# A change to a kernel

A Trainium2 kernel in Tile. Each change is traced through the code before it is run; then its result is given, and at the end why.

## The inputs

From the reference program:

~~~python
D_MODEL = 1024
BATCH = 1
SEQ = 512
DEPTH = 2
N_MIXERS = 2
N_GLA = (DEPTH + 1) // 2
N_MLA = DEPTH // 2
EPS = 1e-6
GLA_HEADS = 4
GLA_DK = D_MODEL // 2 // GLA_HEADS
GLA_DV = D_MODEL // GLA_HEADS
GLA_GATE_RANK = 16
GLA_TAU = 16.0
GLA_CHUNK = 64
MLA_HEADS = 8
MLA_NOPE = 128
MLA_ROPE = 64
MLA_VDIM = 128
MLA_Q_RANK = 384
MLA_KV_RANK = 256
ROPE_THETA = 10000.0
Q_BLOCK = 128
D_FF = -(-8 * D_MODEL // (3 * 256)) * 256
DEPTH_2 = 1
POOL_WIDTH = D_MODEL // 2
POOL_GROUPS = 4
POOL_GROUP_WIDTH = POOL_WIDTH // POOL_GROUPS
POOL_WINDOWS = (2, 4, 8, 16)
CONV_WIDTH = D_MODEL // 2
CONV_KERNEL = 31
N_BRANCHES = 2
IN_WIDTH = POOL_WIDTH + 2 * CONV_WIDTH + N_BRANCHES * D_MODEL
PEER_HEADS = 8
PEER_KEY_DIM = 256
PEER_HALF_DIM = PEER_KEY_DIM // 2
N_KEYS = 128
N_EXPERTS = N_KEYS * N_KEYS
PEER_TOPK_HALF = 16
PEER_TOPK = 16
PEER_CHUNK = 128
N_MOD = 6
_drawn_inputs = setup_inputs
def setup_inputs(seed=0):
    out = dict(first_inputs(seed))
    for name, value in second_inputs(seed + 1).items():
        if name != "x":
            out[name + "_2"] = value
    return out
def setup_inputs(seed=0):
    import zlib
    import numpy as np
    out = dict(_drawn_inputs(seed))
    spreads = {}
    factors = {'norm_mix': 2.87,
     'norm_ffn': 2.754,
     'gla_g_out': 4.477,
     'mla_g_q': 8.0,
     'mla_g_kv': 8.0,
     'final_norm': 2.723,
     'ada_b_2': 5.742,
     'norm1_g_2': 4.989,
     'b_in_2': 34.98,
     'pool_scale_2': 6.468,
     'dw_bias_2': 64.0,
     'conv_ln_g_2': 46.677,
     'conv_ln_b_2': 64.0,
     'norm2_g_2': 19.119}
    for name, (base, spread) in spreads.items():
        noise = np.random.default_rng([zlib.crc32(name.encode()), seed]).standard_normal(out[name].shape)
        drawn = base * np.exp(spread * noise) if base else spread * noise
        out[name] = __import__('jax').numpy.asarray(drawn.astype(out[name].dtype))
    for name, factor in factors.items():
        out[name] = (out[name] * factor).astype(out[name].dtype)
    return out
~~~

## The kernel

This version passes the check below. Parts that the changes do not touch are left out, as marked.

~~~python
from contextlib import ExitStack
import numpy as np
import concourse.bass as bass
import concourse.tile as tile
from concourse import mybir
from concourse._compat import with_exitstack
F32 = mybir.dt.float32
# ... lines 8 to 13 stand in the diff
DRAM = bass.MemoryType.DRAM
P = 128
S = 512
D = 1024
KD = 8
NT = 4
# ... lines 20 to 22 left out
UB = 16
GLA_H = 4
MLA_H = 8
LEVELS = (64, 32, 16, 8, 4, 2, 1)
WINDOWS = (2, 4, 8, 16)
# ... lines 28 to 33 stand in the diff
    return np.arange(a, a + P)
def _blocks():
    seq = []
    def mat(name, layer, rows, cols):
        for k in range(rows):
            seq.append((name, layer, k, cols))
    glr = np.full(P, -1)
    glr[:16] = 3072 + np.arange(16)
    mat("gla_w_in", 0, KD, glr)
# ... lines 43 to 54 stand in the diff
        for half in range(2):
            for i in range(half * 11, half * 11 + 11):
                mat("ffn_w_in", layer, KD, _r(i * P))
                mat("ffn_w_in", layer, KD, _r(DFF + i * P))
            for n in range(8):
# ... lines 60 to 66 stand in the diff
    mat("mla_w_in", 0, KD, np.concatenate([e + 1, e, e + 1, e]))
    for h in range(MLA_H):
        mat("mla_w_kv_up", 0, 2, _r(h * 256))
    seq.extend([("pad",)] * ((-len(seq)) % 4))
    for half in range(2):
# ... lines 72 to 110 left out
VOFF = {}
_o = 0
for _n, _k in _VECS:
    VOFF[_n] = _o
    _o += _k
NV = _o
C_ID, C_IO, C_CM, C_PR, C_FR, C_SG = 0, 128, 256, 384, 448, 449
NC_ = 450
@with_exitstack
def block_kernel(ctx, tc, x_in, wst, vec, cst, gmask, smask, pos, ada1, ada2, wgate, keys, ust, vex, out):
    nc = tc.nc
    V, A_, T_, G_, SP = nc.vector, nc.scalar, nc.tensor, nc.gpsimd, nc.sync
    const = ctx.enter_context(tc.tile_pool(name="const", bufs=1))
    keep = ctx.enter_context(tc.tile_pool(name="keep", bufs=1))
# ... lines 125 to 130 stand in the diff
    vt = const.tile([P, NV], F32, name="vt")
    SP.dma_start(vt, vec)
    ct = const.tile([P, NC_], F32, name="ct")
    SP.dma_start(ct, cst)
    ident = ct[:, C_ID:C_ID + P]
# ... lines 136 to 138 left out
    def vc(name, i, n=1):
        return vt[:, VOFF[name] + i:VOFF[name] + i + n]
    x = [keep.tile([P, S], F32, name=f"x{k}") for k in range(KD)]
    hh = [keep.tile([P, S], F32R, name=f"hh{k}") for k in range(KD)]
    hl = [keep.tile([P, S], F32R, name=f"hl{k}") for k in range(KD)]
# ... lines 144 to 146 left out
    def split(hi, lo, src):
        A_.copy(hi, src)
        V.tensor_sub(lo, src, hi.bitcast(F32))
    def blk(name, n=1):
        while SEQ[state["i"]][0] == "pad":
            state["i"] += 1
        i = state["i"]
        assert SEQ[i][0] == name, (SEQ[i], name)
# ... lines 155 to 161 stand in the diff
            split(whi, wlo, raw)
            state["u"], state["hi"], state["lo"] = u, whi, wlo
        state["i"] = i + n
        s = slice(o * P, (o + n) * P)
        return state["hi"][:, s], state["lo"][:, s]
    def mm3(out_, wh, wl, ah, al, first, last):
        T_.matmul(out_, wh, ah, start=first, stop=False)
        T_.matmul(out_, wh, al, start=False, stop=False)
        T_.matmul(out_, wl, ah, start=False, stop=last)
    def proj(name, ah, al, tag="mm"):
        p = bank(tag)
        n = len(ah)
        for k in range(n):
            wh, wl = blk(name)
            mm3(p, wh, wl, ah[k], al[k], k == 0, k == n - 1)
        return p
    def silu_c(name, l):
        s = sm.tile([P, KD], F32, name=f"sc{l}", bufs=1)
        A_.activation(s, vc(name, 0, KD), AF.Silu)
# ... lines 181 to 200 stand in the diff
        V.scalar_tensor_tensor(o, sc_, 1.0, g, op0=ALU.add, op1=ALU.mult)
        return o
    def rsqrt(src, n, mul, tag):
        v = sm.tile([P, 16], F32, tag=f"rv{tag}", name="rv")[:, :n]
        i = sm.tile([P, 16], I32, tag=f"ri{tag}", name="ri")[:, :n]
        y = sm.tile([P, 16], F32, tag=f"ry{tag}", name="ry")[:, :n]
        t = sm.tile([P, 16], F32, tag=f"rt{tag}", name="rt")[:, :n]
        V.tensor_scalar(v, src, mul, EPS, op0=ALU.mult, op1=ALU.add)
        V.tensor_single_scalar(i, v.bitcast(I32), 1, op=ALU.logical_shift_right)
        V.tensor_scalar(y.bitcast(I32), i, -1.0, float(0x5f3759df), op0=ALU.mult, op1=ALU.add)
        V.tensor_scalar(v, v, -0.5, None, op0=ALU.mult)
        for _ in range(3):
            V.tensor_mul(t, y, y)
            V.tensor_mul(t, t, v)
            V.scalar_tensor_tensor(y, t, 1.5, y, op0=ALU.add, op1=ALU.mult)
        return y
    def colsums(p, col, sqs):
        for c in range(NT):
            for i, s in enumerate(sqs):
                T_.matmul(p[:, col + c:col + c + 1], s[:, c * P:(c + 1) * P], ones,
                          start=i == 0, stop=i == len(sqs) - 1)
    def bcast(y, col):
        p = bank("acc")
        for c in range(NT):
            T_.transpose(p[:, c * P:(c + 1) * P], y[:, col + c:col + c + 1].to_broadcast([P, P]), ident)
        return p
    class Sq:
        def __init__(self, pool, tag):
            self.pool, self.tag, self.n = pool, tag, 0
            self.acc = None
        def add(self, src, scale=None, last=False):
            s = self.pool.tile([P, S], F32, tag=f"sq{self.tag}", bufs=2, name="sq")
            kw = {} if scale is None else {"scale": scale}
            A_.activation(s, src, AF.Square, **kw)
            if self.acc is None:
                self.acc = s
                self.parts = [s]
            elif last:
                self.parts = [self.acc, s]
            else:
                if self.n == 1:
                    a = self.pool.tile([P, S], F32, tag=f"sa{self.tag}", bufs=1, name="sa")
                    V.tensor_add(a, self.acc, s)
                    self.acc = a
                else:
                    V.tensor_add(self.acc, self.acc, s)
                self.parts = [self.acc]
# ... lines 248 to 254 stand in the diff
                                   op0=ALU.add, op1=ALU.subtract)
    def norm_mod(sq, gain, shift):
        p = bank("acc")
        colsums(p, 0, sq.parts)
        modulated(bcast(rsqrt(p[:, :NT], NT, 1.0 / D, "n"), 0), gain, shift)
# ... lines 260 to 290 stand in the diff
            A_.activation(az, az, AF.Exp, scale=-1.0)
# ... lines 292 to 312 stand in the diff
                    s = slice(c * P, (c + 1) * P)
# ... lines 314 to 405 stand in the diff
                for i in range(11):
                    p = proj("ffn_w_in", hh, hl)
                    s = fp.tile([P, S], F32, tag="s", bufs=2, name="s")
                    A_.activation(s, p, AF.Silu)
                    p = proj("ffn_w_in", hh, hl)
                    V.tensor_mul(s, s, p)
                    a = fp.tile([P, S], F32R, name=f"fh{i}")
                    c = fp.tile([P, S], F32R, name=f"fl{i}")
# ... lines 414 to 432 stand in the diff
        SP.dma_start(posi, pos.to_broadcast([P, S]))
        ang = mp.tile([P, S], F32, tag="m1", name="ang")
        V.tensor_copy(ang, posi)
        V.tensor_scalar(ang, ang, ct[:, C_FR:C_FR + 1], None, op0=ALU.mult)
        cosT = mp.tile([P, S], F32, name="cosT")
        sinT = mp.tile([P, S], F32, name="sinT")
        MAGIC = 12582912.0
        tp = 2.0 * np.pi
        parts = []
        r_ = tp
        for _ in range(5):
# ... lines 444 to 449 left out
        V.tensor_scalar(tq, tq, MAGIC, 2048.0, op0=ALU.subtract, op1=ALU.mult)
# ... lines 451 to 454 left out
        V.tensor_scalar(tw, tw, MAGIC, None, op0=ALU.subtract)
        V.scalar_tensor_tensor(ang, tw, -parts[0], ang, op0=ALU.mult, op1=ALU.add)
        for i in range(1, 5):
            V.scalar_tensor_tensor(ang, tq, -parts[i], ang, op0=ALU.mult, op1=ALU.add)
            V.scalar_tensor_tensor(ang, tw, -parts[i], ang, op0=ALU.mult, op1=ALU.add)
        PI = 3.1415925
        V.tensor_scalar(ang, ang, PI, -PI, op0=ALU.min, op1=ALU.max)
        A_.activation(sinT, ang, AF.Sin)
        V.tensor_scalar(sinT, sinT, ct[:, C_SG:C_SG + 1], None, op0=ALU.mult)
        V.tensor_scalar(tw, ang, float(np.pi / 2), None, op0=ALU.add)
        V.tensor_scalar(tq, tw, float(np.pi), -tp, op0=ALU.is_gt, op1=ALU.mult)
# ... lines 466 to 505 stand in the diff
        vn = [mp.tile([P, 1024], F32, name=f"mv{c}") for c in range(NT)]
        for half in range(2):
            pv = [bank("acc") for _ in range(NT)]
            for k in range(2):
# ... lines 510 to 533 stand in the diff
                po = bank("acc")
                for qb in range(NT):
                    n = (qb + 1) * P
                    qs = slice(qb * P, (qb + 1) * P)
                    sc = bank("mm")
                    T_.matmul(sc[:, :n], qn[:, qs], kn[h][:, :n], start=True, stop=False)
                    T_.matmul(sc[:, :n], qr[rr, qs], kr[rr, :n], start=False, stop=True)
                    V.tensor_add(sc[:, qs], sc[:, qs], cm)
# ... lines 542 to 573 stand in the diff
        if n == KD - 1:
            p = bank("acc")
            colsums(p, 0, sq.parts)
            colsums(p, NT, sg.parts)
    r1 = rsqrt(p[:, :NT], NT, 1.0 / D, "n")
    m2 = sm.tile([P, NT], F32, name="m2", bufs=1)
# ... lines 580 to 585 stand in the diff
    modulated(bcast(r2, 0), gains(2, 0, vc("norm1_g_2", 0, KD)), mods[2][:, 0:KD])
    with tc.tile_pool(name="b2", bufs=1) as bp:
        PADC = TAPS - 1
        glu = []
        for n in range(4):
            p = proj("w_in_2", hh, hl)
            t = bp.tile([P, PADC + S], F32, name=f"glu{n}")
            V.memset(t[:, :PADC], 0.0)
            A_.activation(t[:, PADC:], p, AF.Identity, bias=vc("b_in_2", 4 + n))
            glu.append(t)
# ... lines 596 to 609 stand in the diff
            while sh < w:
                nx = bp.tile([P, 16 + S], F32, tag="pq", bufs=2, name="pq")
# ... lines 612 to 618 stand in the diff
            V.tensor_sub(mean[:, :16], e, pt[:, 16:32])
            a = bp.tile([P, S], F32R, name=f"ph{g}")
            c = bp.tile([P, S], F32R, name=f"pl{g}")
            split(a, c, mean)
            ph_.append(a)
            pl_.append(c)
        sg = []
        for n in range(16):
            p = proj("w_in_2", hh, hl)
# ... lines 628 to 647 stand in the diff
            p = proj("pool_up_2", ph_, pl_)
            V.tensor_mul(sg[n], sg[n], p)
        p = bank("acc")
        colsums(p, 0, yc)
# ... lines 652 to 658 stand in the diff
        p = bank("acc")
        colsums(p, 0, s3.parts)
# ... lines 661 to 667 stand in the diff
        for n in range(8):
            p = proj("conv_out_2", ph_, pl_)
# ... lines 670 to 681 stand in the diff
        IT = [pp.tile([P, S], F32, name=f"it{i}") for i in range(3)]
        gd = dr.tile([S // TS, P, P, TS], F32, name="gd")
        with tc.tile_pool(name="sel", bufs=1) as sp:
            VV = [sp.tile([P, PH, 2, 16], F32, name=f"vv{c}") for c in range(NT)]
            II = [sp.tile([P, PH, 2, 16], U32, name=f"ii{c}") for c in range(NT)]
            TOP = [sp.tile([P, PH, 16], F32, name=f"top{c}") for c in range(NT)]
            PO = [sp.tile([P, PH, 16], U32, name=f"po{c}") for c in range(NT)]
            for h in range(PH):
# ... lines 690 to 695 left out
                for c in range(NT):
# ... lines 697 to 700 left out
                    for half in range(2):
                        s = p[:, half * P:(half + 1) * P]
                        v_, i_ = VV[c][:, h, half, :], II[c][:, h, half, :]
# ... lines 704 to 720 left out
            for c in range(NT):
                cs = slice(c * P, (c + 1) * P)
# ... lines 723 to 752 left out
            for s in range(S // TS):
# ... lines 754 to 769 left out
                SP.dma_start(gd[s], sg_)
        with tc.tile_pool(name="exp", bufs=1) as ep:
            for g in range(P // GJ):
                Wh, Wl = [], []
                for j2 in range(g * GJ // 2, (g + 1) * GJ // 2):
# ... lines 775 to 781 stand in the diff
                    split(uh, ul, raw)
                    for jj in range(2):
                        p = bank("mm")
                        for k in range(KD):
                            o = (jj * KD + k) * P
                            mm3(p, uh[:, o:o + P], ul[:, o:o + P], hh[k], hl[k], k == 0, k == KD - 1)
# ... lines 788 to 791 left out
                        wh = ep.tile([P, S], F32R, tag="wh_", bufs=12, name="wh_")
                        wl = ep.tile([P, S], F32R, tag="wl_", bufs=12, name="wl_")
                        split(wh, wl, a)
                        Wh.append(wh)
                        Wl.append(wl)
# ... lines 797 to 803 stand in the diff
                        vh = wp.tile([P, 2048], F32R, tag="whi", name="whi")
                        vl = wp.tile([P, 2048], F32R, tag="wlo", name="wlo")
                        split(vh, vl, raw)
                        for j in range(4):
                            for dd in range(4):
                                o = j * 512 + dd * P
                                i = j4 * 4 + j
# ... lines 811 to 817 stand in the diff
    colsums(p, 0, sq.parts)
    rs = bcast(rsqrt(p[:, :NT], NT, 1.0 / D, "n"), 0)
    for k in range(KD):
        V.scalar_tensor_tensor(x[k], x[k], vc("final_g_2", k), rs, op0=ALU.mult, op1=ALU.mult)
        SP.dma_start(out[k * P:(k + 1) * P, :], x[k])
# ... lines 823 to 842 left out
def _constants():
    c = np.zeros((P, NC_), np.float32)
    i = np.arange(P)
    c[:, C_ID:C_ID + P] = np.eye(P)
    c[:, C_IO:C_IO + P] = i
    c[:, C_CM:C_CM + P] = np.where(i[None, :] <= i[:, None], 0.0, -1.0e30)
    for g, w in enumerate(WINDOWS):
# ... lines 850 to 856 stand in the diff
    gm[:, 7] = np.eye(P)
    sm = np.ones((P, S), np.float32)
    sm[:, ::P] = 0.0
    return c, gm, sm
def kernel(**inputs):
# ... lines 862 to 865 left out
    cst, gm, smk = _constants()
# ... lines 867 to 884 left out
    args = [nc.dram_tensor(k, v.shape, mybir.dt.from_np(v.dtype), kind="ExternalInput").ap()
            for k, v in arrays.items()]
    args.append(nc.dram_tensor("out_0_dram", (D, S), F32, kind="ExternalOutput").ap())
# ... lines 888 to 892 left out
~~~

## The check

Each version is built for the chip and then run in the instruction-level simulator with its race detector on. The run must end, and the outputs must be finite and agree with the reference within bounds. A version can fail by a data race, a semaphore race, a deadlock, NaN or inf, wrong values, a read of memory that it has not written, or a refusal by the build. The simulator fills memory that was never written with NaN and refuses most reads of bytes that still belong to an earlier tile. Tile gives a tile its slot at its first write; tiles of one tag take their slots in the order in which the code first writes them, while other ready work may be reordered; a deadlock over slots is found when the kernel is built.

## Change 1, to the kernel above

~~~diff
--- before.py
+++ after.py
@@ -8,6 +8,7 @@
 F32R = mybir.dt.float32r
 I32 = mybir.dt.int32
 U32 = mybir.dt.uint32
+U8 = mybir.dt.uint8
 AF = mybir.ActivationFunctionType
 ALU = mybir.AluOpType
 PSUM = bass.MemoryType.PSUM
@@ -28,6 +29,7 @@
 TAPS = 31
 PH = 8
 GJ = 8
+RAW = 2
 JG = 4
 TS = 32
 def _r(a):
@@ -43,12 +45,12 @@
     for h in range(GLA_H):
         mat("gla_w_in", 0, KD, _r(h * P))
         mat("gla_w_in", 0, KD, _r(512 + h * P))
-    for n in range(8):
-        mat("gla_w_in", 0, KD, _r(2048 + n * P))
     for half in range(2):
         for k in range(KD):
             for c in range(4):
                 seq.append(("gla_w_in", 0, k, _r(1024 + half * 512 + c * P)))
+        for n in range(4):
+            mat("gla_w_in", 0, KD, _r(2048 + (half * 4 + n) * P))
     for n in range(8):
         mat("gla_w_out", 0, KD, _r(n * P))
     def ffn(layer):
@@ -60,7 +62,7 @@
                 for k in range(half * 11, half * 11 + 11):
                     seq.append(("ffn_w_out", layer, k, _r(n * P)))
     ffn(0)
-    for n in range(5):
+    for n in (3, 4, 0, 1, 2):
         mat("mla_w_in", 0, KD, _r(n * P))
     e = 640 + 2 * np.arange(32)
     mat("mla_w_in", 0, KD, np.concatenate([e, e + 1, e, e + 1]))
@@ -125,6 +127,8 @@
     wp = ctx.enter_context(tc.tile_pool(name="wp", bufs=2))
     sm = ctx.enter_context(tc.tile_pool(name="sm", bufs=2))
     ps = ctx.enter_context(tc.tile_pool(name="ps", bufs=1, space=PSUM))
+    main = ExitStack()
+    mn = main.enter_context(tc.tile_pool(name="mn", bufs=1))
     dr = ctx.enter_context(tc.tile_pool(name="dr", bufs=1, space=DRAM))
     def bank(tag="mm"):
         return ps.tile([P, S], F32, tag=tag, bufs=4, name=tag)
@@ -155,7 +159,7 @@
         u, o = divmod(i, UB)
         assert o + n <= UB
         if state.get("u") != u:
-            raw = wp.tile([P, UB * P], F32, tag="raw", bufs=3, name="raw")
+            raw = wp.tile([P, UB * P], F32, tag="raw", bufs=RAW, name="raw")
             SP.dma_start(raw, wst[u])
             whi = wp.tile([P, UB * P], F32R, tag="whi", name="whi")
             wlo = wp.tile([P, UB * P], F32R, tag="wlo", name="wlo")
@@ -181,20 +185,28 @@
         return s
     def ada(l, w, sc, bias, pieces=range(6)):
         for p in pieces:
-            acc = wp.tile([P, D], F32, tag="acc", bufs=1, name="acc")
-            for k2 in range(KD // 2):
-                raw = wp.tile([P, 2, D], F32, tag="raw", bufs=3, name="raw")
-                SP.dma_start(raw, w[k2 * 2 * P:(k2 + 1) * 2 * P, p * D:(p + 1) * D].rearrange("(k p) n -> p k n", p=P))
-                for i in range(2):
-                    k = 2 * k2 + i
-                    if k == 0:
-                        V.tensor_scalar(acc, raw[:, i], sc[:, 0:1], None, op0=ALU.mult)
-                    else:
-                        V.scalar_tensor_tensor(acc, raw[:, i], sc[:, k:k + 1], acc, op0=ALU.mult, op1=ALU.add)
+            acc = mn.tile([P, D], F32, tag="acc", bufs=1, name="acc")
+            for k in range(KD):
+                raw = mn.tile([P, D], F32, tag="araw", bufs=2, name="araw")
+                SP.dma_start(raw, w[k * P:(k + 1) * P, p * D:(p + 1) * D])
+                if k == 0:
+                    V.tensor_scalar(acc, raw, sc[:, 0:1], None, op0=ALU.mult)
+                else:
+                    V.scalar_tensor_tensor(acc, raw, sc[:, k:k + 1], acc, op0=ALU.mult, op1=ALU.add)
+                if k < KD - 1:
+                    yield
             pm = bank("acc")
             for n in range(8):
                 T_.matmul(pm[:, n:n + 1], acc[:, n * P:(n + 1) * P], ones, start=True, stop=True)
             V.tensor_add(mods[l][:, p * 8:(p + 1) * 8], pm[:, :8], bias[:, p * 8:(p + 1) * 8])
+            yield
+    side = {"g": iter(())}
+    def step(n=1):
+        for _ in range(n):
+            next(side["g"], None)
+    def rest():
+        for _ in side["g"]:
+            pass
     def gains(l, which, g):
         o = sca[:, (l * 2 + which) * KD:(l * 2 + which + 1) * KD]
         sc_ = mods[l][:, (1 + 3 * which) * KD:(2 + 3 * which) * KD]
@@ -248,7 +260,7 @@
             self.n += 1
     def modulated(rs, gain, shift):
         for k in range(KD):
-            t = sm.tile([P, S], F32, tag="tmp", bufs=2, name="tmp")
+            t = mn.tile([P, S], F32, tag="tmp", bufs=2, name="tmp")
             V.scalar_tensor_tensor(t, x[k], gain[:, k:k + 1], rs, op0=ALU.mult, op1=ALU.mult)
             A_.activation(hh[k], t, AF.Identity, bias=shift[:, k:k + 1])
             V.scalar_tensor_tensor(hl[k], t, shift[:, k:k + 1], hh[k].bitcast(F32),
@@ -260,31 +272,30 @@
     def residual(n, p, gate):
         V.scalar_tensor_tensor(x[n], p, gate[:, n:n + 1], x[n], op0=ALU.mult, op1=ALU.add)
     sc0 = silu_c("c", 0)
-    ada(0, ada1[0], sc0, vc("ada_b", 0, 48), [0, 1])
-    sq = Sq(sm, "a")
+    sq = Sq(mn, "a")
     for k in range(KD):
         SP.dma_start(x[k], x_in[k * P:(k + 1) * P, :])
         sq.add(x[k], last=k == KD - 1)
+    side["g"] = ada(0, ada1[0], sc0, vc("ada_b", 0, 48), [1, 0])
+    rest()
+    side["g"] = ada(0, ada1[0], sc0, vc("ada_b", 0, 48), range(2, 6))
     norm_mod(sq, gains(0, 0, vc("norm_mix", 0, KD)), mods[0][:, 0:KD])
     with tc.tile_pool(name="gla", bufs=1) as gp:
-        gm = gp.tile([P, 8, P], I32, name="gm")
+        gm = gp.tile([P, 8, P], U8, name="gm")
         SP.dma_start(gm, gmask)
-        smk = gp.tile([P, S], F32, tag="at", bufs=2, name="smk")
+        smk = gp.tile([P, S], F32, tag="at", bufs=4, name="smk")
         SP.dma_start(smk, smask)
-        wg = gp.tile([16, S], F32, tag="kn", bufs=2, name="wg")
+        wg = gp.tile([16, S], F32, tag="kn", bufs=3, name="wg")
         SP.dma_start(wg, wgate)
-        vn = [gp.tile([P, 1024], F32, name=f"vn{c}") for c in range(NT)]
-        sr = [gp.tile([P, S], F32, name=f"sr{n}") for n in range(8)]
         p = proj("gla_w_in", hh, hl)
-        glr = gp.tile([16, S], F32, tag="kn", bufs=2, name="glr")
+        glr = gp.tile([16, S], F32, tag="kn", bufs=3, name="glr")
         A_.copy(glr, p[:16, :])
-        q, kk, b = [], [], []
-        for h in range(GLA_H):
+        def gate(h):
             z = bank("acc")
             T_.matmul(z, wg[:, h * P:(h + 1) * P], glr, start=True, stop=True)
             bg = vc("gla_b_gate", h)
-            az = gp.tile([P, S], F32, tag="lv", bufs=4, name="az")
-            mz = gp.tile([P, S], F32, tag="lv", bufs=4, name="mz")
+            az = gp.tile([P, S], F32, tag="lv", bufs=3, name="az")
+            mz = gp.tile([P, S], F32, tag="lv", bufs=3, name="mz")
             bh = gp.tile([P, S], F32, tag="b", bufs=4, name="b")
             A_.activation(az, z, AF.Abs, bias=bg)
             V.tensor_scalar(mz, z, bg, 0.0, op0=ALU.add, op1=ALU.min)
@@ -292,21 +303,87 @@
             A_.activation(az, az, AF.Ln, bias=1.0)
             V.tensor_sub(mz, mz, az)
             V.tensor_tensor_scan(bh, smk, mz, 0.0, op0=ALU.mult, op1=ALU.add)
-            b.append(bh)
-        for h in range(GLA_H):
-            p = proj("gla_w_in", hh, hl)
-            qh = gp.tile([P, S], F32, tag="q", bufs=3, name="q")
-            A_.activation(qh, p, AF.Copy, scale=float(P) ** -0.5)
-            p = proj("gla_w_in", hh, hl)
-            kh = gp.tile([P, S], F32, tag="k", bufs=3, name="k")
-            A_.copy(kh, p)
-            q.append(qh)
-            kk.append(kh)
-        for n in range(8):
-            p = proj("gla_w_in", hh, hl)
-            A_.activation(sr[n], p, AF.Silu)
-        for half in range(2):
-            pv = [bank("acc") for _ in range(NT)]
+            return bh
+        def intra(b, q, k):
+            b4 = b.rearrange("p (c i) -> p c i", c=NT)
+            last = b4[:, :, P - 1:P]
+            qx = gp.tile([P, S], F32, tag="qi", bufs=3, name="qi")
+            A_.activation(qx, b, AF.Exp, scale=1.0 / 16)
+            G_.tensor_mul(qx, qx, q)
+            el = gp.tile([P, NT], F32, tag="el", bufs=3, name="el")
+            A_.activation(el, last, AF.Exp, scale=1.0 / 16)
+            kx = gp.tile([P, S], F32, tag="lv", bufs=3, name="kx")
+            G_.tensor_sub(kx.rearrange("p (c i) -> p c i", c=NT), last.to_broadcast([P, NT, P]), b4)
+            A_.activation(kx, kx, AF.Exp, scale=1.0 / 16)
+            G_.tensor_mul(kx, kx, k)
+            p = bank("acc")
+            for c in range(NT):
+                T_.transpose(p[:, c * P:(c + 1) * P], kx[:, c * P:(c + 1) * P], ident)
+            kn = gp.tile([P, S], F32, tag="kn", bufs=3, name="kn")
+            A_.copy(kn, p)
+            a = gp.tile([P, S], F32, tag="at", bufs=4, name="at")
+            G_.memset(a, 0.0)
+            a4 = a.rearrange("p (c i) -> p c i", c=NT)
+            for li, s in enumerate(LEVELS + (0,)):
+                p = bank("acc")
+                if s:
+                    e = gp.tile([P, S], F32, tag="lv", bufs=3, name="e")
+                    g = S // (2 * s)
+                    ev = e.rearrange("p (g two s) -> p g two s", two=2, s=s)
+                    bv = b.rearrange("p (g two s) -> p g two s", two=2, s=s)
+                    ref = bv[:, :, 0, s - 1:s].to_broadcast([P, g, s])
+                    G_.tensor_sub(ev[:, :, 1, :], bv[:, :, 1, :], ref)
+                    G_.tensor_sub(ev[:, :, 0, :], ref, bv[:, :, 0, :])
+                    A_.activation(e, e, AF.Exp, scale=1.0 / 16)
+                    qv = q.rearrange("p (g two s) -> p g two s", two=2, s=s)
+                    kv = k.rearrange("p (g two s) -> p g two s", two=2, s=s)
+                    V.tensor_mul(ev[:, :, 1, :], ev[:, :, 1, :], qv[:, :, 1, :])
+                    V.tensor_mul(ev[:, :, 0, :], ev[:, :, 0, :], kv[:, :, 0, :])
+                    le, ri = e, e
+                else:
+                    le, ri = k, q
+                for c in range(NT):
+                    cs = slice(c * P, (c + 1) * P)
+                    T_.matmul(p[:, cs], le[:, cs], ri[:, cs], start=True, stop=True)
+                V.copy_predicated(a4, gm[:, li:li + 1, :].to_broadcast([P, NT, P]),
+                                  p.rearrange("p (c i) -> p c i", c=NT))
+            return a, qx, kn, el
+        def output(h, vn, sr, a, qx, kn, el):
+            st = None
+            po = [bank("acc"), bank("acc")]
+            w = (h % 2) * 256
+            for c in range(NT):
+                cs = slice(c * P, (c + 1) * P)
+                for vv in range(2):
+                    if c:
+                        T_.matmul(po[vv][:, cs], st[:, vv * P:(vv + 1) * P], qx[:, cs], start=True, stop=False)
+                    T_.matmul(po[vv][:, cs], vn[c][:, w + vv * P:w + (vv + 1) * P], a[:, cs],
+                              start=c == 0, stop=True)
+                if c < NT - 1:
+                    pk = bank("mm")
+                    T_.matmul(pk[:, :256], kn[:, cs], vn[c][:, w:w + 256], start=True, stop=True)
+                    sn = gp.tile([P, 256], F32, tag="st", bufs=2, name="st")
+                    if c:
+                        V.scalar_tensor_tensor(sn, st, el[:, c:c + 1], pk[:, :256], op0=ALU.mult, op1=ALU.add)
+                    else:
+                        V.tensor_copy(sn, pk[:, :256])
+                    st = sn
+            hs = Sq(mn, "a")
+            o2 = []
+            for vv in range(2):
+                o = gp.tile([P, S], F32, tag="o", bufs=4, name="o")
+                A_.copy(o, po[vv])
+                hs.add(o, last=vv == 1)
+                o2.append(o)
+            p = bank("acc")
+            colsums(p, 0, hs.parts)
+            rs = bcast(rsqrt(p[:, :NT], NT, 1.0 / 256, "o"), 0)
+            for vv in range(2):
+                V.scalar_tensor_tensor(o2[vv], o2[vv], vc("gla_g_out", vv), rs, op0=ALU.mult, op1=ALU.mult)
+                G_.tensor_mul(o2[vv], sr[vv], o2[vv])
+            return o2
+        def values():
+            pv = [bank("mm") for _ in range(NT)]
             for k in range(KD):
                 wh, wl = blk("gla_w_in", 4)
                 for c in range(NT):
@@ -314,92 +391,50 @@
                     T_.matmul(pv[c], hh[k][:, s], wh, start=k == 0, stop=False)
                     T_.matmul(pv[c], hl[k][:, s], wh, start=False, stop=False)
                     T_.matmul(pv[c], hh[k][:, s], wl, start=False, stop=k == KD - 1)
+            out_ = []
             for c in range(NT):
-                A_.copy(vn[c][:, half * 512:(half + 1) * 512], pv[c])
+                v_ = gp.tile([P, S], F32, tag="vn", bufs=8, name="vn")
+                A_.copy(v_, pv[c])
+                out_.append(v_)
+            return out_
+        ins = []
+        bs = [gate(h) for h in range(GLA_H)]
         for h in range(GLA_H):
-            b4 = b[h].rearrange("p (c i) -> p c i", c=NT)
-            last = b4[:, :, P - 1:P]
-            qx = gp.tile([P, S], F32, tag="qi", bufs=2, name="qi")
-            A_.activation(qx, b[h], AF.Exp, scale=1.0 / 16)
-            V.tensor_mul(qx, qx, q[h])
-            el = gp.tile([P, NT], F32, tag="el", bufs=2, name="el")
-            A_.activation(el, last, AF.Exp, scale=1.0 / 16)
-            kx = gp.tile([P, S], F32, tag="lv", bufs=4, name="kx")
-            V.tensor_sub(kx.rearrange("p (c i) -> p c i", c=NT), last.to_broadcast([P, NT, P]), b4)
-            A_.activation(kx, kx, AF.Exp, scale=1.0 / 16)
-            V.tensor_mul(kx, kx, kk[h])
-            p = bank("acc")
-            for c in range(NT):
-                T_.transpose(p[:, c * P:(c + 1) * P], kx[:, c * P:(c + 1) * P], ident)
-            kn = gp.tile([P, S], F32, tag="kn", bufs=2, name="kn")
-            A_.copy(kn, p)
-            a = gp.tile([P, S], F32, tag="at", bufs=2, name="at")
-            V.memset(a, 0.0)
-            a4 = a.rearrange("p (c i) -> p c i", c=NT)
-            for li, s in enumerate(LEVELS + (0,)):
-                p = bank("mm")
-                if s:
-                    e = gp.tile([P, S], F32, tag="lv", bufs=4, name="e")
-                    g = S // (2 * s)
-                    ev = e.rearrange("p (g two s) -> p g two s", two=2, s=s)
-                    bv = b[h].rearrange("p (g two s) -> p g two s", two=2, s=s)
-                    ref = bv[:, :, 0, s - 1:s].to_broadcast([P, g, s])
-                    V.tensor_sub(ev[:, :, 1, :], bv[:, :, 1, :], ref)
-                    V.tensor_sub(ev[:, :, 0, :], ref, bv[:, :, 0, :])
-                    A_.activation(e, e, AF.Exp, scale=1.0 / 16)
-                    qv = q[h].rearrange("p (g two s) -> p g two s", two=2, s=s)
-                    kv = kk[h].rearrange("p (g two s) -> p g two s", two=2, s=s)
-                    V.tensor_mul(ev[:, :, 1, :], ev[:, :, 1, :], qv[:, :, 1, :])
-                    V.tensor_mul(ev[:, :, 0, :], ev[:, :, 0, :], kv[:, :, 0, :])
-                    le, ri = e, e
-                else:
-                    le, ri = kk[h], q[h]
-                for c in range(NT):
-                    cs = slice(c * P, (c + 1) * P)
-                    T_.matmul(p[:, cs], le[:, cs], ri[:, cs], start=True, stop=True)
-                V.copy_predicated(a4, gm[:, li:li + 1, :].to_broadcast([P, NT, P]),
-                                  p.rearrange("p (c i) -> p c i", c=NT))
-            st = None
-            po = [bank("acc"), bank("acc")]
-            for c in range(NT):
-                cs = slice(c * P, (c + 1) * P)
-                for vv in range(2):
-                    vs = slice(h * 256 + vv * P, h * 256 + (vv + 1) * P)
-                    if c:
-                        T_.matmul(po[vv][:, cs], st[:, vv * P:(vv + 1) * P], qx[:, cs], start=True, stop=False)
-                    T_.matmul(po[vv][:, cs], vn[c][:, vs], a[:, cs], start=c == 0, stop=True)
-                if c < NT - 1:
-                    pk = bank("mm")
-                    T_.matmul(pk[:, :256], kn[:, cs], vn[c][:, h * 256:(h + 1) * 256], start=True, stop=True)
-                    sn = gp.tile([P, 256], F32, tag="st", bufs=2, name="st")
-                    if c:
-                        V.scalar_tensor_tensor(sn, st, el[:, c:c + 1], pk[:, :256], op0=ALU.mult, op1=ALU.add)
-                    else:
-                        V.tensor_copy(sn, pk[:, :256])
-                    st = sn
-            hs = Sq(sm, "a")
-            o2 = []
-            for vv in range(2):
-                o = gp.tile([P, S], F32, tag="o", bufs=2, name="o")
-                A_.copy(o, po[vv])
-                hs.add(o, last=vv == 1)
-                o2.append(o)
-            p = bank("acc")
-            colsums(p, 0, hs.parts)
-            rs = bcast(rsqrt(p[:, :NT], NT, 1.0 / 256, "o"), 0)
-            for vv in range(2):
-                n = 2 * h + vv
-                V.scalar_tensor_tensor(o2[vv], o2[vv], vc("gla_g_out", vv), rs, op0=ALU.mult, op1=ALU.mult)
-                V.tensor_mul(sr[n], sr[n], o2[vv])
-                split(hh[n], hl[n], sr[n])
-        ada(0, ada1[0], sc0, vc("ada_b", 0, 48), range(2, 6))
-        sq = Sq(sm, "a")
+            p = proj("gla_w_in", hh, hl)
+            qh = gp.tile([P, S], F32, tag="q", bufs=3, name="q")
+            A_.activation(qh, p, AF.Copy, scale=float(P) ** -0.5)
+            p = proj("gla_w_in", hh, hl)
+            kh = gp.tile([P, S], F32, tag="k", bufs=4, name="k")
+            A_.copy(kh, p)
+            step(2)
+            ins.append(intra(bs[h], qh, kh))
+        og = []
+        for half in range(2):
+            vn = values()
+            sr = []
+            for n in range(4):
+                p = proj("gla_w_in", hh, hl)
+                t = gp.tile([P, S], F32, tag="sr", bufs=4, name="sr")
+                A_.activation(t, p, AF.Silu)
+                sr.append(t)
+                step(2)
+            for hj in range(2):
+                h = 2 * half + hj
+                if h == 2:
+                    for i, o in enumerate(og):
+                        split(hh[i], hl[i], o)
+                    og = []
+                og += output(h, vn, sr[2 * hj:2 * hj + 2], *ins[h])
+        rest()
+        for i, o in enumerate(og):
+            split(hh[4 + i], hl[4 + i], o)
+        sq = Sq(mn, "a")
         for n in range(8):
             p = proj("gla_w_out", hh, hl)
             residual(n, p, mods[0][:, 16:24])
             sq.add(x[n], last=n == KD - 1)
     norm_mod(sq, gains(0, 1, vc("norm_ffn", 0, KD)), mods[0][:, 24:32])
-    def ffn(l, mid):
+    def ffn(l):
         with tc.tile_pool(name=f"ffn{l}", bufs=1) as fp:
             for half in range(2):
                 fh, fl = [], []
@@ -414,19 +449,17 @@
                     split(a, c, s)
                     fh.append(a)
                     fl.append(c)
+                    step(3)
                 for n in range(8):
                     p = proj("ffn_w_out", fh, fl)
                     residual(n, p, mods[l][:, 40:48])
                     if half:
                         yield n, fp
-                if not half:
-                    mid()
-    def mid0():
-        sc = silu_c("c", 0)
-        ada(1, ada1[1], sc, vc("ada_b", 48, 48))
-    sq = Sq(sm, "a")
-    for n, _ in ffn(0, mid0):
+    side["g"] = ada(1, ada1[1], sc0, vc("ada_b", 48, 48))
+    sq = Sq(mn, "a")
+    for n, _ in ffn(0):
         sq.add(x[n], last=n == KD - 1)
+    rest()
     norm_mod(sq, gains(1, 0, vc("norm_mix", KD, KD)), mods[1][:, 0:KD])
     with tc.tile_pool(name="mla", bufs=1) as mp:
         posi = mp.tile([P, S], I32, tag="m0", name="posi")
@@ -466,40 +499,39 @@
         V.tensor_add(tw, tw, tq)
         V.tensor_scalar(tw, tw, PI, -PI, op0=ALU.min, op1=ALU.max)
         A_.activation(cosT, tw, AF.Sin)
-        cq = []
-        s1, s2 = Sq(sm, "a"), Sq(sm, "a")
+        cq = {}
         pst = bank("acc")
-        for n in range(5):
-            p = proj("mla_w_in", hh, hl)
-            c = mp.tile([P, S], F32, tag=f"m{n}", name="cq")
-            A_.copy(c, p)
-            (s1 if n < 3 else s2).add(c, last=n in (2, 4))
-            cq.append(c)
-            if n == 2:
-                colsums(pst, 0, s1.parts)
+        ch, cl = {}, {}
+        def latent(ns, col, width, gname, tag):
+            sq = Sq(mn, "a")
+            for i, n in enumerate(ns):
+                p = proj("mla_w_in", hh, hl)
+                c = mp.tile([P, S], F32, tag=f"m{n}", name="cq")
+                A_.copy(c, p)
+                sq.add(c, last=i == len(ns) - 1)
+                cq[n] = c
+            colsums(pst, col, sq.parts)
+            rs = bcast(rsqrt(pst[:, col:col + NT], NT, 1.0 / width, tag), 0)
+            for i, n in enumerate(ns):
+                V.scalar_tensor_tensor(cq[n], cq[n], vc(gname, i), rs, op0=ALU.mult, op1=ALU.mult)
+                kw = {"tag": "pT", "bufs": 4} if n > 2 else {}
+                ch[n] = mp.tile([P, S], F32R, name=f"ch{n}", **kw)
+                cl[n] = mp.tile([P, S], F32R, name=f"cl{n}", **kw)
+                split(ch[n], cl[n], cq[n])
+        latent((3, 4), 0, 256, "mla_g_kv", "o")
+        latent((0, 1, 2), NT, 384, "mla_g_q", "n")
+        cqh, cql = [ch[n] for n in range(3)], [cl[n] for n in range(3)]
+        ckh, ckl = [ch[3], ch[4]], [cl[3], cl[4]]
         pa = proj("mla_w_in", hh, hl)
         kr = mp.tile([P, S], F32, name="kr")
         V.tensor_mul(kr, pa, cosT)
         pb = proj("mla_w_in", hh, hl)
-        t = sm.tile([P, S], F32, tag="tmp", bufs=2, name="tmp")
+        t = mn.tile([P, S], F32, tag="tmp", bufs=2, name="tmp")
         V.tensor_mul(t, pb, sinT)
         V.tensor_add(kr, kr, t)
-        colsums(pst, NT, s2.parts)
-        yq = rsqrt(pst[:, :NT], NT, 1.0 / 384, "n")
-        yk = rsqrt(pst[:, NT:2 * NT], NT, 1.0 / 256, "o")
-        bk, bq = bcast(yk, 0), bcast(yq, 0)
-        ch, cl = [], []
-        for n in range(5):
-            g = vc("mla_g_q", n) if n < 3 else vc("mla_g_kv", n - 3)
-            V.scalar_tensor_tensor(cq[n], cq[n], g, bq if n < 3 else bk, op0=ALU.mult, op1=ALU.mult)
-            a = mp.tile([P, S], F32R, name=f"ch{n}")
-            c = mp.tile([P, S], F32R, name=f"cl{n}")
-            split(a, c, cq[n])
-            ch.append(a)
-            cl.append(c)
         kn = []
         for h in range(MLA_H):
-            p = proj("mla_w_kv_up", ch[3:], cl[3:])
+            p = proj("mla_w_kv_up", ckh, ckl)
             t = mp.tile([P, S], F32, tag=f"m{h}", name="kn")
             A_.copy(t, p)
             kn.append(t)
@@ -510,24 +542,24 @@
                 wh, wl = blk("mla_w_kv_up", 4)
                 for c in range(NT):
                     s = slice(c * P, (c + 1) * P)
-                    T_.matmul(pv[c], ch[3 + k][:, s], wh, start=k == 0, stop=False)
-                    T_.matmul(pv[c], cl[3 + k][:, s], wh, start=False, stop=False)
-                    T_.matmul(pv[c], ch[3 + k][:, s], wl, start=False, stop=k == 1)
+                    T_.matmul(pv[c], ckh[k][:, s], wh, start=k == 0, stop=False)
+                    T_.matmul(pv[c], ckl[k][:, s], wh, start=False, stop=False)
+                    T_.matmul(pv[c], ckh[k][:, s], wl, start=False, stop=k == 1)
             for c in range(NT):
                 A_.copy(vn[c][:, half * 512:(half + 1) * 512], pv[c])
         scale = 192.0 ** -0.5
         cm = ct[:, C_CM:C_CM + P]
         for j in range(4):
-            pa = proj("mla_w_q_up", ch[:3], cl[:3])
+            pa = proj("mla_w_q_up", cqh, cql)
             qr = mp.tile([P, S], F32, tag="qr", bufs=2, name="qr")
             V.tensor_mul(qr, pa, cosT)
-            pb = proj("mla_w_q_up", ch[:3], cl[:3])
-            t = sm.tile([P, S], F32, tag="tmp", bufs=2, name="tmp")
+            pb = proj("mla_w_q_up", cqh, cql)
+            t = mn.tile([P, S], F32, tag="tmp", bufs=2, name="tmp")
             V.tensor_mul(t, pb, sinT)
             V.tensor_add(qr, qr, t)
             for hj in range(2):
                 h = 2 * j + hj
-                p = proj("mla_w_q_up", ch[:3], cl[:3])
+                p = proj("mla_w_q_up", cqh, cql)
                 qn = mp.tile([P, S], F32, tag="qn", bufs=2, name="qn")
                 A_.copy(qn, p)
                 rr = slice(hj * 64, hj * 64 + 64)
@@ -542,32 +574,30 @@
                     mx = sm.tile([P, 4], F32, tag="mx", bufs=4, name="mx")
                     V.reduce_max(mx[:, 0:1], sc[:, :n], axis=mybir.AxisListType.X)
                     V.tensor_scalar(mx[:, 1:2], mx[:, 0:1], -scale, None, op0=ALU.mult)
-                    pr = mp.tile([P, S], F32, tag="pr", bufs=2, name="pr")
+                    pr = mp.tile([P, S], F32, tag="pr", bufs=4, name="pr")
                     A_.activation(pr[:, :n], sc[:, :n], AF.Exp, bias=mx[:, 1:2], scale=scale,
                                   accum_out=mx[:, 2:3])
                     V.reciprocal(mx[:, 3:4], mx[:, 2:3])
                     V.tensor_scalar(pr[:, :n], pr[:, :n], mx[:, 3:4], None, op0=ALU.mult)
-                    pt = bank("mm")
+                    pt = bank("acc")
                     for kb in range(qb + 1):
                         T_.transpose(pt[:, kb * P:(kb + 1) * P], pr[:, kb * P:(kb + 1) * P], ident)
-                    pT = mp.tile([P, S], F32, tag="pT", bufs=2, name="pT")
+                    pT = mp.tile([P, S], F32, tag="pT", bufs=4, name="pT")
                     V.tensor_copy(pT[:, :n], pt[:, :n])
                     for kb in range(qb + 1):
                         T_.matmul(po[:, qs], vn[kb][:, h * P:(h + 1) * P], pT[:, kb * P:(kb + 1) * P],
                                   start=kb == 0, stop=kb == qb)
                 A_.copy(hh[h], po)
                 V.tensor_sub(hl[h], po, hh[h].bitcast(F32))
-        sq = Sq(sm, "a")
+        sq = Sq(mn, "a")
         for n in range(8):
             p = proj("mla_w_out", hh, hl)
             residual(n, p, mods[1][:, 16:24])
             sq.add(x[n], last=n == KD - 1)
     norm_mod(sq, gains(1, 1, vc("norm_ffn", KD, KD)), mods[1][:, 24:32])
-    def mid1():
-        sc = silu_c("c_2", 1)
-        ada(2, ada2, sc, vc("ada_b_2", 0, 48))
-    sq, sg = Sq(sm, "a"), Sq(None, "b")
-    for n, fp in ffn(1, mid1):
+    side["g"] = ada(2, ada2, silu_c("c_2", 1), vc("ada_b_2", 0, 48))
+    sq, sg = Sq(mn, "a"), Sq(None, "b")
+    for n, fp in ffn(1):
         sg.pool = fp
         sq.add(x[n], last=n == KD - 1)
         sg.add(x[n], scale=vc("final_norm", n), last=n == KD - 1)
@@ -580,6 +610,7 @@
     V.tensor_mul(m2, r1, r1)
     V.tensor_mul(m2, m2, p[:, NT:2 * NT])
     r2 = rsqrt(m2, NT, 1.0 / D, "o")
+    rest()
     rs = bcast(r1, 0)
     for k in range(KD):
         V.scalar_tensor_tensor(x[k], x[k], vc("final_norm", k), rs, op0=ALU.mult, op1=ALU.mult)
@@ -596,14 +627,26 @@
         yc = []
         for n in range(4):
             p = proj("w_in_2", hh, hl)
-            t = sm.tile([P, S], F32, tag="tmp", bufs=2, name="tmp")
+            t = mn.tile([P, S], F32, tag="tmp", bufs=2, name="tmp")
             A_.activation(t, p, AF.Sigmoid, bias=vc("b_in_2", 8 + n))
             V.tensor_mul(glu[n][:, PADC:], glu[n][:, PADC:], t)
+        def conv():
+            for n in range(4):
+                y = bp.tile([P, S], F32, name=f"yc{n}")
+                kx = VOFF["dw_kernel_2"] + n * TAPS
+                yc.append(y)
+                V.tensor_scalar(y, glu[n][:, 0:S], vt[:, kx:kx + 1], vc("dw_bias_2", n), op0=ALU.mult, op1=ALU.add)
+                for j in range(1, TAPS):
+                    V.scalar_tensor_tensor(y, glu[n][:, j:j + S], vt[:, kx + j:kx + j + 1], y,
+                                           op0=ALU.mult, op1=ALU.add)
+                    yield
+        side["g"] = conv()
         ph_, pl_ = [], []
         for g in range(4):
             p = proj("w_in_2", hh, hl)
+            step(6)
             w = WINDOWS[g]
-            pt = bp.tile([P, 16 + S], F32, tag="pp", bufs=3, name="pp")
+            pt = bp.tile([P, 16 + S], F32, tag="pp", bufs=2, name="pp")
             G_.memset(pt[:, :16], 0.0)
             A_.activation(pt[:, 16:], p, AF.Identity, bias=vc("b_in_2", g))
             cur, sh = pt, 1
@@ -612,7 +655,7 @@
                 G_.memset(nx[:, :16], 0.0)
                 G_.tensor_add(nx[:, 16:], cur[:, 16:], cur[:, 16 - sh:16 + S - sh])
                 cur, sh = nx, sh * 2
-            mean = bp.tile([P, S], F32, tag="pm", bufs=2, name="pm")
+            mean = bp.tile([P, S], F32, tag="pm", bufs=1, name="pm")
             V.scalar_tensor_tensor(mean, cur[:, 16:], 1.0 / w, pt[:, 16:], op0=ALU.mult, op1=ALU.subtract)
             e = sm.tile([P, 16], F32, tag="e16", name="e16")
             V.tensor_mul(e, cur[:, 16:32], ct[:, C_PR + 16 * g:C_PR + 16 * g + 16])
@@ -628,20 +671,14 @@
             t = bp.tile([P, S], F32, name=f"sg{n}")
             A_.activation(t, p, AF.Sigmoid, bias=vc("b_in_2", 12 + n))
             sg.append(t)
-        for n in range(4):
-            y = bp.tile([P, S], F32, name=f"yc{n}")
-            kx = VOFF["dw_kernel_2"] + n * TAPS
-            V.tensor_scalar(y, glu[n][:, 0:S], vt[:, kx:kx + 1], vc("dw_bias_2", n), op0=ALU.mult, op1=ALU.add)
-            for j in range(1, TAPS):
-                V.scalar_tensor_tensor(y, glu[n][:, j:j + S], vt[:, kx + j:kx + j + 1], y,
-                                       op0=ALU.mult, op1=ALU.add)
-            yc.append(y)
+            step(7)
+        rest()
         mh, ml = [], []
         for g in range(4):
             p = bank("mm")
             wh, wl = blk("pool_w_2")
             mm3(p, wh, wl, ph_[g], pl_[g], True, True)
-            t = sm.tile([P, S], F32, tag="tmp", bufs=2, name="tmp")
+            t = mn.tile([P, S], F32, tag="tmp", bufs=2, name="tmp")
             A_.activation(t, p, AF.Copy, scale=vc("pool_scale_2", g))
             split(ph_[g], pl_[g], t)
         for n in range(8):
@@ -652,7 +689,7 @@
         mu = sm.tile([P, NT], F32, name="mu", bufs=1)
         V.tensor_scalar(mu, p[:, :NT], 1.0 / 512, None, op0=ALU.mult)
         mb = bcast(mu, 0)
-        s3 = Sq(sm, "a")
+        s3 = Sq(mn, "a")
         for n in range(4):
             V.tensor_sub(yc[n], yc[n], mb)
             s3.add(yc[n], last=n == 3)
@@ -661,7 +698,7 @@
         rs = bcast(rsqrt(p[:, :NT], NT, 1.0 / 512, "n"), 0)
         for n in range(4):
             V.scalar_tensor_tensor(yc[n], yc[n], vc("conv_ln_g_2", n), rs, op0=ALU.mult, op1=ALU.mult)
-            t = sm.tile([P, S], F32, tag="tmp", bufs=2, name="tmp")
+            t = mn.tile([P, S], F32, tag="tmp", bufs=2, name="tmp")
             A_.activation(t, yc[n], AF.Sigmoid, bias=vc("conv_ln_b_2", n))
             V.scalar_tensor_tensor(yc[n], yc[n], vc("conv_ln_b_2", n), t, op0=ALU.add, op1=ALU.mult)
             split(ph_[n], pl_[n], yc[n])
@@ -670,12 +707,13 @@
             V.tensor_mul(sg[8 + n], sg[8 + n], p)
             V.tensor_add(sg[n], sg[n], sg[8 + n])
             split(hh[n], hl[n], sg[n])
-        sq = Sq(sm, "a")
+        sq = Sq(mn, "a")
         for n in range(8):
             p = proj("w_out_2", hh, hl)
             residual(n, p, mods[2][:, 16:24])
             sq.add(x[n], last=n == KD - 1)
     norm_mod(sq, gains(2, 1, vc("norm2_g_2", 0, KD)), mods[2][:, 24:32])
+    main.close()
     with tc.tile_pool(name="peer", bufs=1) as pp:
         ky = pp.tile([P, 2, P], F32, name="ky")
         SP.dma_start(ky, keys)
@@ -775,7 +813,7 @@
                     if j2 % (JG // 2) == 0:
                         gt = ep.tile([P, S // TS, JG, TS], F32, tag="gt", bufs=2, name="gt")
                         SP.dma_start(gt, gd[:, :, 2 * j2:2 * j2 + JG, :].rearrange("s p j t -> p s j t"))
-                    raw = wp.tile([P, 2048], F32, tag="raw", bufs=3, name="raw")
+                    raw = wp.tile([P, 2048], F32, tag="raw", bufs=RAW, name="raw")
                     SP.dma_start(raw, ust[j2])
                     uh = wp.tile([P, 2048], F32R, tag="whi", name="whi")
                     ul = wp.tile([P, 2048], F32R, tag="wlo", name="wlo")
@@ -797,7 +835,7 @@
                 for half in range(2):
                     acc = [bank("acc") for _ in range(4)]
                     for j4 in range(GJ // 4):
-                        raw = wp.tile([P, 2048], F32, tag="raw", bufs=3, name="raw")
+                        raw = wp.tile([P, 2048], F32, tag="raw", bufs=RAW, name="raw")
                         r0 = (g * GJ + j4 * 4) * P
                         SP.dma_start(raw.rearrange("p (j d) -> p j d", j=4),
                                      vex[r0:r0 + 4 * P, half * 512:(half + 1) * 512].rearrange("(j p) d -> p j d", p=P))
@@ -811,7 +849,8 @@
                                 mm3(acc[dd], vh[:, o:o + P], vl[:, o:o + P], Wh[i], Wl[i], i == 0, i == GJ - 1)
                     for dd in range(4):
                         residual(half * 4 + dd, acc[dd], mods[2][:, 40:48])
-    sq = Sq(sm, "a")
+    fin = ctx.enter_context(tc.tile_pool(name="fin", bufs=1))
+    sq = Sq(fin, "a")
     for n in range(KD):
         sq.add(x[n], last=n == KD - 1)
     p = bank("acc")
@@ -850,7 +889,7 @@
         c[:, C_PR + 16 * g:C_PR + 16 * g + 16] = 1.0 / np.minimum(np.arange(1, 17), w)
     c[:, C_FR] = (10000.0 ** (-np.arange(0, 64, 2) / 64)).astype(np.float32)[i % 32]
     c[:, C_SG] = np.where(i % 64 < 32, -1.0, 1.0)
-    gm = np.zeros((P, 8, P), np.int32)
+    gm = np.zeros((P, 8, P), np.uint8)
     for n, s in enumerate(LEVELS):
         lo, up = (i // s) % 2 == 0, (i // s) % 2 == 1
         gm[:, n] = lo[:, None] & up[None, :] & ((i // (2 * s))[:, None] == (i // (2 * s))[None, :])
~~~

### Trace

1. The hunks in order.
- `U8` and `RAW = 2` are added.
- The `gla_w_in` block order interleaves values with the output gate; `mla_w_in` order becomes 3, 4, 0, 1, 2.
- A pool `mn` on its own `main` stack takes the tags `acc`, `araw`, `tmp`, `sqa`, `saa`; `raw` drops from 3 to 2 slots.
- `ada` becomes a generator, driven by `step` and `rest`.
- GLA is split into `gate`, `intra`, `output`, `values`; tag depths change, some work goes to `G_`, and the mask becomes uint8.
- `ffn` loses `mid` and steps `ada`.
- MLA gains `latent`; `ch3`, `cl3`, `ch4`, `cl4` share tag `pT`; `pt` moves to bank `acc`.
- The depthwise conv becomes a generator; `pp` and `pm` shrink.
- `main.close()` precedes `peer`, and `fin` serves the last norm.

2. Weight order. Glr takes 8 blocks and the heads 64, so `values()` starts at index 72, a multiple of 4, and `blk("gla_w_in", 4)` satisfies `assert o + n <= UB`. Half 0 takes 32 + 32 and ends at 136; half 1 starts there, also aligned, and ends at 200, the old total. The gate column is `2048 + (half * 4 + n) * P`. Head h = 2·half + hj uses `sr[2 * hj:2 * hj + 2]`, which are columns 2h and 2h+1. `w = (h % 2) * 256` indexes the 512-wide half tile: heads 2 and 3 read 0 and 256 of half 1. In MLA, `latent((3, 4), ...)` precedes `latent((0, 1, 2), ...)`, as the stream does, and gains are indexed by `i`. Data and order agree.

3. Does the generator `ada` write `mods` before each read? Pieces `[1, 0]` are drained by `rest()` before `gains(0, 0, ...)`. `range(2, 6)` yields 32 times; steps give 4·2 + 8·2 = 24, and `rest()` precedes the first `residual` on `mods[0][:, 16:24]`. Layer 1 needs 48; the FFN offers 22·3 = 66. Layer 2 is the same, with `rest()` before `gains(2, 0, ...)`. `acc` has one slot, freed by the eight matmuls of its piece; `araw` has two, each read by one vector instruction. Every writer comes first.

4. Can the slots of GLA lock? All four `intra` calls are written before `output(0)`. Tag `kn` has 3 slots: wg, glr, kn0; kn1 takes wg's and kn2 takes glr's, both released by the gates. Then kn3 needs kn0, whose readers are the `pk` matmuls in `output(0)`, written later. Likewise qx3 needs qx0 and el3 needs el0. Does `output(0)` depend on `intra(3)` through any ring?

5. Tag `acc` of PSUM is shared. The transposes of head 3 read kx3, which needs only `lv`, b3 and k3, so their bank is written and then held until kn3 can be copied. That leaves 3 of 4 banks. The eight level banks of head 3 need `lv` and at3; `at` has 4 slots (smk, at0, at1, at2), and at3 takes smk's, free after the scans. They write and release through the 3 banks. Then `po` takes two and the colsums bank the last; `po` is released by `A_.copy(o, po[vv])`, so `bcast` follows. `pk` uses `mm`, which no `intra` now uses. Output 0 therefore needs nothing from kn3 or qx3, and ready work may pass the blocked instructions. The wait is one-directional.

6. The other GLA rings. `o` has 4: heads 0 and 1 fill them; at `h == 2` the splits into `hh[0..3]` free them before `output(2)` writes. Those splits follow the second `values()` and all gate projections in code, so the old `hh` has been read. Half-1 `sr` needs half-0 `sr`, freed by `G_.tensor_mul(o2[vv], sr[vv], o2[vv])` of outputs 0 and 1, which do not need half 1. `vn` has 8 slots and 8 tiles. `q` has 3: q3 takes q0 after `intra(0)`. No cycle appears.

7. Operands. The new `G_` instructions touch qx, q, kx, k, b, e, a, sr and o2, all SBUF; the Trainium skill's PSUM page bars GpSimd only from PSUM. `e` is written in both halves before Exp. The mask is `U8` in the tile, in `_constants`, and in the input dtype taken from the array, with values 0 and 1; `copy_predicated` itself is otherwise unaltered. The Trainium skill does not say which mask dtypes that instruction takes, and nothing printed refuses uint8.

8. Space at GLA, bytes per partition. Moves outside: old raw 24576 + acc 4096 + tmp, sq, sa 10240 = 38912; new raw 16384 + `mn` 22528 = 38912. GLA old: 4096 gm + 4096 at + 4096 kn + 16384 vn + 16384 sr + 6144 q + 6144 k + 8192 b + 8192 lv + 4096 qi + 2048 st + 4096 o + 64 el = 83,932 or so.

9. Correcting that sum: it is 83968 + 64 = 84032. New: 1024 + 8192 + 6144 + 16384 + 8192 + 6144 + 8192 + 8192 + 6144 + 6144 + 2048 + 8192 + 96 = 85088, growth 1056. With `keep` about 49920, whi, wlo and raw 49152, `mn` 22528, constants about 3488 and small tiles about 1408, the total is near 211584, against the about 208 KiB that the Trainium skill's SBUF page leaves. Some constants and small tiles stand on left-out lines, so the margin of about 1.2 KB is not exact.

10. MLA: `pr` and `pT` add 8 KiB, and four latent tiles moved into `pT` remove 8 KiB. The first pT is written after ch3 to cl4 were last read by the kv projections; those are earlier work that needs no pT. `pst` holds one `acc` bank through both latents; the second colsums clears bits but not columns 0..3, already read for `rsqrt`. In attention `po` plus `pt` fit four banks.

11. Conv: 4·30 = 120 yields against 4·6 + 16·7 = 136 steps, plus `rest()` before `colsums(p, 0, yc)`. `glu` is complete before `side["g"] = conv()`. `pt` and the two `pq` tiles suffice; `pm` is consumed by its split.

12. `main.close()` comes after the last printed `mn` use; `fin` opens after `peer` closes. `dr` was opened after `mn` but lies in DRAM, so SBUF nesting holds.

13. The forecast is a pass. The riskiest access is kn3 into kn0's slot; it closes because `output(0)` runs on `mm`, three `acc` banks and already written tiles. The residual risk is the narrow GLA space and the uint8 mask.

Verdict before the run: it passes the check (chance of passing: 80 in 100).

### Result

The version passed the check.

## Why change 1 passed

A near version deadlocked:

~~~text
DeadlockException: Deadlock detected!
Tile at_782 (needed by I-783, InstMemset from kernel.py::325) is waiting for a slot of tag 'at' (without tag= or offset=, a tile's tag is its name) of pool 'gla' (bufs=3); all of that tag's slots are held by at_412, at_597, smk_281.
Tile araw_1256 (needed by I-1257, InstDMACopy from kernel.py::191) is waiting for a slot of tag 'araw' (without tag= or offset=, a tile's tag is its name) of pool 'mn' (bufs=2); all of that tag's slots are held by araw_1217, araw_1220.
[cut]
~~~

From that version to this one:

~~~diff
--- before.py
+++ after.py
@@ -30,5 +30,5 @@
 PH = 8
 GJ = 8
-RAW = 3
+RAW = 2
 JG = 4
 TS = 32
@@ -284,5 +284,5 @@
         gm = gp.tile([P, 8, P], U8, name="gm")
         SP.dma_start(gm, gmask)
-        smk = gp.tile([P, S], F32, tag="at", bufs=3, name="smk")
+        smk = gp.tile([P, S], F32, tag="at", bufs=4, name="smk")
         SP.dma_start(smk, smask)
         wg = gp.tile([16, S], F32, tag="kn", bufs=3, name="wg")
@@ -297,5 +297,5 @@
             az = gp.tile([P, S], F32, tag="lv", bufs=3, name="az")
             mz = gp.tile([P, S], F32, tag="lv", bufs=3, name="mz")
-            bh = gp.tile([P, S], F32, tag="b", bufs=3, name="b")
+            bh = gp.tile([P, S], F32, tag="b", bufs=4, name="b")
             A_.activation(az, z, AF.Abs, bias=bg)
             V.tensor_scalar(mz, z, bg, 0.0, op0=ALU.add, op1=ALU.min)
@@ -322,5 +322,5 @@
             kn = gp.tile([P, S], F32, tag="kn", bufs=3, name="kn")
             A_.copy(kn, p)
-            a = gp.tile([P, S], F32, tag="at", bufs=3, name="at")
+            a = gp.tile([P, S], F32, tag="at", bufs=4, name="at")
             G_.memset(a, 0.0)
             a4 = a.rearrange("p (c i) -> p c i", c=NT)
@@ -394,13 +394,13 @@
             out_ = []
             for c in range(NT):
-                v_ = gp.tile([P, S], F32, tag="vn", bufs=5, name="vn")
+                v_ = gp.tile([P, S], F32, tag="vn", bufs=8, name="vn")
                 A_.copy(v_, pv[c])
                 out_.append(v_)
             return out_
         ins = []
+        bs = [gate(h) for h in range(GLA_H)]
         for h in range(GLA_H):
-            b = gate(h)
             p = proj("gla_w_in", hh, hl)
-            qh = gp.tile([P, S], F32, tag="q", bufs=4, name="q")
+            qh = gp.tile([P, S], F32, tag="q", bufs=3, name="q")
             A_.activation(qh, p, AF.Copy, scale=float(P) ** -0.5)
             p = proj("gla_w_in", hh, hl)
@@ -408,5 +408,5 @@
             A_.copy(kh, p)
             step(2)
-            ins.append(intra(b, qh, kh))
+            ins.append(intra(bs[h], qh, kh))
         og = []
         for half in range(2):
~~~

The tightest place is the `at` ring against the four `acc` banks. Each `a` lives from `intra` until the `vn`-by-`a` matmuls of `output`, and all four `intra` calls are written before the first `output`. With `bufs=4` the slots go to `smk`, at0, at1 and at2, and at3 takes the slot of `smk` after the last scan. All gates are written first, so no scan waits behind an `intra`.

The near version had `bufs=3` and called `gate(h)` inside the loop. Its message shows at_782 waiting on smk_281, at_412 and at_597: the third `a`. `smk` was kept for `gate(3)`. That gate's `z` is an `acc` bank, first written after the eight level banks of `intra(2)`, and those are released only by `copy_predicated` into at_782. at0 and at1 wait for `output(0)` and `output(1)`, whose `po` banks come later still. The ring closes. The `araw_1256` line is likely a consequence: `pm` queues on `acc` too.

The rule, that tiles of one tag are first written in code order, is stated with the check; the message names the tag. By the code, the hoist alone with three `at` slots would likely still lock at at3, since `po` follows head 3's level banks (not run).

The trace in hindsight. Step 5 decided it: it gave at3 the slot of `smk`, "free after the scans", and ran head 3's level banks and then `po`, the colsums bank and `bcast` through the three remaining `acc` banks. That is the ring on which the near version locked. Step 13 ranks kn3 as riskiest; the near run names `at` instead, a ring that step 5 had already closed.

One number is false: step 8's "83,932 or so" for the old GLA tiles. The listed terms give 83968 + 64 = 84032, as step 9 corrects.

The pass settles that the tiles fit, though the total of 211584 in step 9 rested on left-out lines, and that the builder and simulator take the uint8 mask, which step 7 left open. It shows nothing about the chip.

To carry over. When producers of several heads are all written before their first consumer, count each ring's slots against the tiles alive at once, and check that a reader freeing a slot does not need a PSUM bank queued behind the instruction that waits for that slot.
